# A change to a kernel

A Trainium2 kernel in Tile. Each change is traced through the code before it is run; then its result is given, and at the end why.

## The inputs

From the reference program:

~~~python
D_MODEL = 1024
BATCH = 1
SEQ = 128
DEPTH = 2
DEC_BATCH = 1
DEC_SEQ = 512
PAST_LEN = 128
GRID_W = 64
N_DIRS = 2
D_A = D_MODEL // 4
RW_HEAD = 64
H_A = D_A // RW_HEAD
LORA_W = 64
LORA_A = 64
LORA_G = 128
D_B = D_MODEL // 2
DIFF_DH = 64
H_B = D_B // (2 * DIFF_DH)
D_C = D_MODEL // 4
HY_ORDER = 2
HY_DIRS = 2
HY_BANDS = 16
HY_EMB = 1 + 2 * HY_BANDS
HY_FFN = 64
HY_TARGET = 1e-2
HY_SHORT_PCT = 0.3
HY_LONG_PCT = 1.5
D_FF = 4 * D_MODEL
ROPE_BASE = 10000.0
Q_BLOCK = 128
RMS_EPS = 1e-6
GN_EPS = 64e-5
COL_SIZES = (3 * D_A, 2 * LORA_W, 2 * LORA_A, LORA_G, D_B, D_B, D_B, 3 * D_C)
IN_COLS = sum(COL_SIZES)
kernel_name = 'hybrid_rwkv7_diffattn_hyena_dit_step'
_first_inputs = setup_inputs
_narrow_inputs = setup_inputs
~~~

The reference program's inputs, by name, type and shape:

~~~text
x_prompt: float32 [1, 128, 1024]
x_sample: float32 [1, 512, 1024]
state_rwkv: float32 [1, 2, 2, 4, 64, 64]
cache_k: float32 [1, 2, 128, 4, 2, 64]
cache_v: float32 [1, 2, 128, 4, 128]
c: float32 [1, 1024]
c_ctx: float32 [1024]
w_mod: float32 [2, 1024, 6144]
b_mod: float32 [2, 6144]
g_mix_pre: float32 [2, 1024]
g_mix_post: float32 [2, 1024]
g_ffn_pre: float32 [2, 1024]
g_ffn_post: float32 [2, 1024]
w_in: float32 [2, 1024, 3456]
rwkv_conv: float32 [2, 3, 768]
rwkv_w0: float32 [2, 2, 256]
rwkv_w2: float32 [2, 2, 64, 256]
rwkv_a0: float32 [2, 2, 256]
rwkv_a2: float32 [2, 2, 64, 256]
rwkv_g2: float32 [2, 128, 256]
rwkv_kk: float32 [2, 256]
rwkv_ka: float32 [2, 256]
rwkv_rk: float32 [2, 4, 64]
rwkv_ln_w: float32 [2, 256]
rwkv_ln_b: float32 [2, 256]
diff_lq1: float32 [2, 64]
diff_lk1: float32 [2, 64]
diff_lq2: float32 [2, 64]
diff_lk2: float32 [2, 64]
diff_subln: float32 [2, 128]
hy_conv_w: float32 [2, 3, 768]
hy_conv_b: float32 [2, 768]
hy_w1: float32 [2, 33, 64]
hy_b1: float32 [2, 64]
hy_freq: float32 [2, 64]
hy_w2: float32 [2, 64, 64]
hy_b2: float32 [2, 64]
hy_w3: float32 [2, 64, 1024]
hy_decay: float32 [2, 256]
hy_bias: float32 [2, 2, 256]
w_out: float32 [2, 1024, 1024]
w_ff1: float32 [2, 1024, 4096]
w_ff2: float32 [2, 4096, 1024]
~~~

## The kernel

This version passes the check below. Parts that the changes do not touch are left out, as marked.

~~~python
import math
from contextlib import ExitStack
import numpy as np
import concourse.bass as bass
import concourse.tile as tile
from concourse import mybir
F32 = mybir.dt.float32
F32R = mybir.dt.float32r
F16 = mybir.dt.float16
AF = mybir.ActivationFunctionType
ALU = mybir.AluOpType
AX = mybir.AxisListType
PSUM = bass.MemoryType.PSUM
P = 128
NL = 2
TL = 512
TC = 128
T = TL + TC
NT = T // P
D = 1024
KD = D // P
CW = math.exp(-0.5)
MAGIC = 1.5 * 2.0 ** 23
TWO_PI_HI = 6.28125
TWO_PI_LO = 2.0 * math.pi - 6.28125
V_GMP, V_GFP, V_RCONV, V_W0, V_A0, V_KK, V_KA, V_RK, V_LNW, V_LNB = 0, 8, 16, 34, 38, 42, 44, 46, 48, 50
V_HCONV, V_HCB, V_HBIAS, V_SUBLN, V_B1, V_FREQ, V_B2 = 52, 70, 76, 80, 81, 82, 83
NV = 84
def _round12(x):
    m, e = np.frexp(np.asarray(x, np.float64))
    return np.ldexp(np.rint(m * 4096.0) / 4096.0, e)
def _hl(c):
    h = _round12(c)
    return h.astype(np.float32), _round12(c - h).astype(np.float32)
def _consts():
# ... lines 36 to 59 left out
    cs = np.stack([np.tile(np.cos(ang), (2, 1)), np.tile(np.sin(ang) * sgn, (2, 1))], 1)
# ... lines 61 to 82 left out
    def pack(ms):
        out = []
        for m in ms:
            h, l = _hl(m)
            for q in (h, l):
                out.append(q.reshape(-1, P, q.shape[1]).transpose(1, 0, 2).reshape(P, -1))
        return np.ascontiguousarray(np.stack(out, 1).reshape(P, -1))
# ... lines 90 to 94 left out
class Net:
    def __init__(self, ctx, tc, I, O, dbg=None, nl=NL):
        self.ctx, self.tc, self.nc, self.I, self.O = ctx, tc, tc.nc, I, O
        self.dbg = dbg or {}
        self.nl = nl
        self.n = 0
        self.rr = self.nff = 0
    def psum(self, c, **kw):
        for nm, n in kw.items():
            self.n += 1
            setattr(self, nm, c.enter_context(self.tc.tile_pool(name=f"{nm}_{self.n}", bufs=n, space=PSUM,
                                                                reuse_waits="tile")))
    def sb(self, c, name, bufs, side=None):
        self.n += 1
        kw = {} if side is None else {"side": side}
        return c.enter_context(self.tc.tile_pool(name=f"{name}_{self.n}", bufs=bufs, reuse_waits="tile", **kw))
    def t(self, pool, shape, dt=F32, tag=None, nm=None, bufs=None):
        self.n += 1
        nm = nm or tag
        kw = {} if bufs is None else {"bufs": bufs}
        return pool.tile(shape, dt, name=f"{nm}_{self.n}", tag=tag, **kw)
    def split(self, h, l, src, he="v", le="v"):
        self.copy(he, h, src)
        eng = {"v": self.nc.vector, "g": self.nc.gpsimd}[le]
        eng.tensor_tensor(out=l, in0=src, in1=h.bitcast(F32), op=ALU.subtract)
    def copy(self, e, out, in_):
        if e == "a":
            self.nc.scalar.copy(out, in_)
        elif e == "v":
            self.nc.vector.tensor_copy(out, in_)
        else:
            self.nc.gpsimd.tensor_copy(out, in_)
    def pairA(self, dt, nm):
        x = self.t(self.pA, [P, 2, T], dt, "A", nm)
        return x[:, 0], x[:, 1]
    def pb2(self, nm="b2"):
        return self.t(self.b2, [P, 2, 512], F32, "b2", nm)
    def phz(self, nm="hz"):
        return self.t(self.hz, [P, 2, 512], F32, "hz", nm)
    def pb1(self, nm="b1"):
        return self.t(self.b1, [P, 512], F32, "b1", nm)
    def pc1(self, nm="c1"):
        return self.t(self.c1, [P, 512], F32, "c1", nm)
    def tr(self, out, in_):
        self.nc.tensor.transpose(out, in_, self.ident)
    def mm3(self, out, a, b, first, last):
        nc = self.nc
        nc.tensor.matmul(out, a[0], b[0], start=first, stop=False)
        nc.tensor.matmul(out, a[0], b[1], start=False, stop=False)
        nc.tensor.matmul(out, a[1], b[0], start=False, stop=last)
    def hl_tiles(self, pool):
        if pool is None:
            return self.t(self.pwh, [P, 1024], F32R, "wh"), self.t(self.pwl, [P, 1024], F32R, "wl")
        return tuple(self.t(pool, [P, 1024], F32R, tg) for tg in ("sh", "sl"))
    def load_w(self, src, pool=None):
        nc = self.nc
        r = self.t(self.pwr, [P, 1024], F32, "wr")
        nc.sync.dma_start(r, src)
        h, l = self.hl_tiles(pool)
        self.rr += 1
        self.split(h, l, r, he="a" if self.rr % 2 else "v", le="g" if self.rr % 3 == 0 else "v")
        return h, l
    def col(self, i, n=1, p0=0, p1=P):
        return self.vec[p0:p1, i:i + n]
    def setup(self):
        nc, tc, ctx, I = self.nc, self.tc, self.ctx, self.I
        ep = lambda *a, **k: ctx.enter_context(tc.tile_pool(*a, **k))
# ... lines 162 to 168 left out
        def cload(name, shape, dt=F32):
            x = self.t(pc, shape, dt, name)
            (nc.sync if dt == F32 else nc.gpsimd).dma_start(x, I["k_" + name])
            return x
# ... lines 173 to 196 left out
        nc, I = self.nc, self.I
# ... lines 198 to 222 left out
    def mod_bias(self, l, g, pool):
        bm = self.mt(pool, "mbias")
        self.nc.gpsimd.memset(bm, 0.0)
        for j in range(4):
            self.nc.sync.dma_start(bm[32 * j:32 * j + 2], self.I["bmod"][l, g, j])
        return bm
    def mod_group(self, l, g, pool, res, big=False):
        nc, I = self.nc, self.I
        bm = None
        ps = self.t(self.pm, [P, 512], F32, self.pmtag, "psmod")
# ... lines 233 to 259 left out
    def mt(self, pool, nm):
        return self.t(pool, [P, T], F32, "S", nm)[:, :512]
    def mod_cols(self, rows):
        ps = self.t(self.pm, [P, 512], F32, self.pmtag, "pscol")
        for q in range(4):
            self.tr(ps[:, q * P:(q + 1) * P], rows[:, q * P:(q + 1) * P])
        v = ps.rearrange("p (q j c) -> p j q c", q=4, j=4)
        return lambda j: lambda a: v[:, j + a, :, 0:2]
    def mod_scale(self, ps, gi, nm, vec):
        g = self.t(self.pl, [P, KD, 2], F32, nm)
        for a in range(2):
            gain = vec[:, gi + 4 * a:gi + 4 * a + 4].unsqueeze(2).to_broadcast([P, 4, 2])
            self.nc.vector.scalar_tensor_tensor(out=g[:, 4 * a:4 * a + 4], in0=ps(a), scalar=1.0, in1=gain,
                                                op0=ALU.add, op1=ALU.mult)
        return g
    def mod_shift(self, ps, nm):
        s = self.t(self.pl, [P, KD, 2], F32, nm)
        for a in range(2):
            self.nc.vector.tensor_copy(s[:, 4 * a:4 * a + 4], ps(a))
        return s
    def mod_rows(self, rows, js):
        d = self.t(self.pd, [2, 1024], F32, f"grow{self.n}")
        for a, j in enumerate(js):
            self.nc.sync.dma_start(d[:, a * 512:a * 512 + 512], rows[32 * j:32 * j + 2])
        return d
    def mod_gate(self, d, pool):
        out = []
        for c in range(2):
            g = self.t(pool, [P, 1024], F32, f"gate{c}", bufs=1)
            self.nc.sync.dma_start(g, d[c:c + 1].partition_broadcast(P))
            out.append(g.rearrange("p (a b) -> p a b", a=2))
        return out
    def mods(self, l, pool):
        rs = []
        yield from self.mod_group(l, 0, pool, rs)
        cols = self.mod_cols(rs[0])
        self.S1 = self.mod_shift(cols(0), "S1")
        self.G1 = self.mod_scale(cols(2), V_GMP, "G1", self.vecs[l])
        yield
    def mods_late(self, l, pool, out):
        rs = []
        yield from self.mod_group(l, 1, pool, rs, True)
        d1 = self.mod_rows(rs[0], (0, 1))
        S2 = self.mod_shift(self.mod_cols(rs[0])(2), "S2")
        yield
        yield from self.mod_group(l, 2, pool, rs, True)
        G2 = self.mod_scale(self.mod_cols(rs[1])(0), V_GFP, "G2", self.vecs[l])
        d2 = self.mod_rows(rs[1], (2, 3))
        out += [d1, S2, G2, d2]
        yield
    def rstd(self, pool, ss, n, eps, shape, nm="rstd"):
        r = self.t(pool, shape, F32, nm + "m")
        self.nc.gpsimd.tensor_scalar(out=r, in0=ss, scalar1=1.0 / n, scalar2=eps, op0=ALU.mult, op1=ALU.add)
        o = self.t(pool, shape, F32, nm)
        self.last_rstd = self.nc.gpsimd.tensor_tensor(
            out=o, in0=r, in1=self.mhalf[:shape[0]].to_broadcast(shape), op=ALU.pow).ins
        return o
    def denseA(self, src, act, apart=False):
        h, l = self.load_w(src)
        ps = self.pb2("psA")
        def mm(k, i, a, b, hf):
            self.nc.tensor.matmul(ps[:, hf, :320], (h, l)[a][:, k * P:(k + 1) * P],
                                  act[b][k][:, hf * 320:hf * 320 + 320],
                                  start=k == 0 and i == 0, stop=k == KD - 1 and i == 2)
# ... lines 324 to 334 left out
        return ps[:, :, :320]
    def denseB(self, pss, srcs, act, order=None, need=None):
        n = len(srcs)
        order = order or range(n)
        for q, i in enumerate(order):
            for k in (2 * i, 2 * i + 1) if need else ():
                need(k)
            w = self.load_w(srcs[i])
            for j in range(NT):
                self.pairs(pss[j], w, act, i, j, q == 0, q == n - 1)
    def pairs(self, ps, w, act, i, j, first, last):
        for kk in range(2):
            k = 2 * i + kk
            a = (act[0][k][:, j * P:(j + 1) * P], act[1][k][:, j * P:(j + 1) * P])
            b = (w[0][:, kk * 512:kk * 512 + 512], w[1][:, kk * 512:kk * 512 + 512])
            self.mm3(ps, a, b, first and kk == 0, last and kk == 1)
    def five(self):
        return [self.pc1("psB") for _ in range(NT)]
    def dense_apart(self, ws, act):
        n = len(ws)
        for j in range(NT):
            ps = self.pc1("psD")
            for i in range(n):
                self.pairs(ps, ws[i], act, i, j, i == 0, i == n - 1)
            yield j, ps
    def ff_load(self, sa, px):
        w = {"raw": self.t(self.pwr, [P, 1024], F32, "wr", "ffa")}
        self.nc.sync.dma_start(w["raw"], sa)
        self.ff_split(w, w["raw"], ("B11", "B21"), px)
        return w
    def ff_split(self, w, x, nm, px):
        h, l = self.hl_tiles(None if self.nff % 2 else px)
        self.nff += 1
        self.split(h, l, x, "a", "v")
        for i, n in enumerate(nm):
            w[n] = (h[:, i * 512:i * 512 + 512], l[:, i * 512:i * 512 + 512])
    def ff_load_rest(self, w, sb, px):
# ... lines 372 to 375 left out
        t4 = self.t(px, [P, 512], F32, "x4r", bufs=1)
        lo, hi = slice(0, 512), slice(512, 1024)
        sub = lambda o, x, y: nc.gpsimd.tensor_tensor(out=o, in0=x, in1=y, op=ALU.subtract)
        sub(t[:, hi], b[:, hi], b[:, lo])
# ... lines 380 to 387 left out
    def ff_prod(self, w, a):
        ps = self.pc1("psF")[:, :320]
        for i in range(4):
            self.mm3(ps, [x[:, i * P:i * P + P] for x in w], a[i], i == 0, i == 3)
        return ps
# ... lines 393 to 410 left out
    def ff_square(self, r, out):
        for i, (h, l) in enumerate(out):
            x = r[:, i].rearrange("p a t -> p (a t)")
            self.nc.vector.scalar_tensor_tensor(out=x, in0=x, scalar=0.0, in1=x, op0=ALU.max, op1=ALU.mult)
            self.split(h, l, x, "a", "v")
    def ff_pair(self, w, A, tmp, out):
# ... lines 417 to 419 left out
        add = lambda o, a, b, e=nc.vector, op=ALU.add: e.tensor_tensor(out=o, in0=a, in1=b, op=op)
        nc.scalar.copy(c12, self.ff_prod(w["B11"], A["A11"]))
        add(c11, c12, self.ff_prod(w["B21"], A["A12"]))
        nc.scalar.copy(c22, self.ff_prod(w["T1"], A["S1"]))
        add(c12, c12, self.ff_prod(w["T2"], A["S2"]))
        add(c21, c12, self.ff_prod(w["T3"], A["S3"]))
# ... lines 426 to 430 left out
    def ff_first(self, ys):
        A = {"A11": [], "A12": []}
        for y in ys:
            x = self.t(self.pA, [P, 2, 2, 320], F32R, "A", "ffA")
            self.split(x[:, 0], x[:, 1], y[:, :, :320], "a", "v")
            for b in range(2):
                A[("A11", "A12")[b]].append((x[:, 0, b], x[:, 1, b]))
        return A
    def ff_rest(self, ys, A, pool, tmp):
# ... lines 440 to 446 left out
        for i, y in enumerate(ys):
            if i % 2 == 0:
                t0 = tl(tmp, "f")
            x, t2 = t0[:, :, i % 2], tl(pool, "Ax")
            t2s.append(t2)
            self.split(x[:, 0], x[:, 1], y[:, 0, 320:], "a", "v")
            self.split(t2[:, 0, 0], t2[:, 1, 0], y[:, 1, 320:], "a", "v")
            A["A21"].append((x[:, 0], x[:, 1]))
            A["A22"].append((t2[:, 0, 0], t2[:, 1, 0]))
        for i, y in enumerate(ys):
            t1, t2 = tl(self.pA, "A"), t2s[i]
# ... lines 458 to 468 left out
            for n, x, q in (("S1", t1, 0), ("S2", t1, 1), ("S3", t2, 1), ("S4", t3, i % 2)):
                A[n].append((x[:, 0, q], x[:, 1, q]))
    def conv(self, u, w0, step, out, bias=None):
        nc = self.nc
        wm, wc, wp = (self.col(w0 + j * step) for j in range(3))
        if bias is None:
            nc.scalar.activation(out, u, AF.Copy, scale=wc)
        else:
            nc.scalar.activation(out, u, AF.Identity, scale=wc, bias=bias)
        for a, b in ((0, TL), (TL, T)):
            nc.vector.scalar_tensor_tensor(out=out[:, a + 1:b], in0=u[:, a:b - 1], scalar=wm, in1=out[:, a + 1:b],
                                           op0=ALU.mult, op1=ALU.add)
            nc.vector.scalar_tensor_tensor(out=out[:, a:b - 1], in0=u[:, a + 1:b], scalar=wp, in1=out[:, a:b - 1],
                                           op0=ALU.mult, op1=ALU.add)
    def h2(self, x):
        return x.rearrange("p (h n) -> p h n", h=2)
    def mm640(self, lhsT, rhs, parts=P):
        ps = self.phz("ps640")
        pairs = lhsT if isinstance(lhsT, list) else [(lhsT, rhs)]
        for hf in range(2):
            for i, (a, b) in enumerate(pairs):
                self.nc.tensor.matmul(ps[:parts, hf, :320], a, b[:, hf * 320:hf * 320 + 320],
                                      start=i == 0, stop=i == len(pairs) - 1)
        return ps[:parts, :, :320]
    def headscale(self, pool, sq, n, eps, fn):
        nc = self.nc
        ps = self.pb1("pshs")
        for j in range(NT):
            nc.tensor.matmul(ps[:, 2 * j:2 * j + 2], sq[:, j * P:(j + 1) * P], self.hsum, start=True, stop=True)
        m = self.t(pool, [P, 2 * NT], F32, "hsm")
        nc.vector.tensor_scalar(out=m, in0=ps[:, :2 * NT], scalar1=1.0 / n, scalar2=eps, op0=ALU.mult, op1=ALU.add)
        r = self.t(pool, [P, 2 * NT], F32, "hsr")
        nc.gpsimd.tensor_tensor(out=r, in0=m, in1=self.mhalf.to_broadcast([P, 2 * NT]), op=ALU.pow)
        rb = sq
        nc.vector.tensor_copy(rb.rearrange("p (j f) -> p j f", f=64), r.unsqueeze(2).to_broadcast([P, 2 * NT, 64]))
        yield
        for a, b in ((0, 384), (384, T)):
            ps = self.pb1("pshb")
            for j in range(a, b, P):
                self.tr(ps[:, j - a:j - a + P], rb[:, j:j + P])
            fn(slice(a, b), ps[:, :b - a])
            yield
    def attention(self, l, pool, head, fill, back):
        units = []
        stages = (self.at_scores, self.at_values, self.at_out)
        todo = [(h, j) for h in range(4) for j in range(NT)]
        nxt = head
        for n in range(len(todo) + 2):
            if n < len(todo):
                h, j = todo[n]
                if j == 0:
                    head = nxt
                    self.at_v(l, h, head)
                    head["yb"] = self.t(pool, [P, T], F32, "yb", bufs=1)
                if j == 2 and h < 3:
                    nxt = self.at_head(l, h + 1)
                units.append({"j": j, "h": h, "head": head})
            for k, f in enumerate(stages):
                if 0 <= n - k < len(todo):
                    f(units[n - k], pool)
            for _ in range(2):
                next(back, None)
            if n >= 16:
                next(fill, None)
        for _ in back:
            pass
        for _ in fill:
            pass
    def at_tile(self, nm):
        return self.t(self.pA, [P, 2, T], F32, "A", nm)
    def at_head(self, l, h):
        nc, I = self.nc, self.I
        rot = [(i + 16) % 32 for i in range(32)]
        kr = self.at_tile("kr").rearrange("p a t -> p (a t)")
        vq = self.at_tile("vq").rearrange("p a t -> p (a t)")
        nc.sync.dma_start(kr[:, TL:T], I["cache_kT"][l, h])
        nc.sync.dma_start(kr[:, T:T + TC], self.Qd[4 + h][:, TL:])
        nc.sync.dma_start(kr[:, T + TC:T + 2 * TC], self.Qd[h][:, TL:])
        q = vq[:, 768:]
        for isq in range(2):
            u, sh = (self.t(self.pS, [P, T], F32, "S", nm)[:, :TL] for nm in ("ql", "rsh"))
            nc.sync.dma_start(u, self.Qd[h if isq else 4 + h][:, :TL])
            nc.vector.stream_shuffle(sh, u, rot)
            nc.gpsimd.tensor_tensor(out=sh, in0=sh, in1=self.rope[:, 1], op=ALU.mult)
            nc.vector.tensor_tensor(out=u, in0=u, in1=self.rope[:, 0], op=ALU.mult)
            nc.vector.tensor_tensor(out=q if isq else kr[:, :TL], in0=u, in1=sh, op=ALU.add)
        return {"kr": kr, "vq": vq}
    def at_v(self, l, h, head):
        vt = head["vq"][:, :(NT + 1) * P].rearrange("p (j t) -> p j t", t=P)
        hs = slice(h * P, (h + 1) * P)
        self.nc.sync.dma_start(vt[:, :NT], self.Vd[:, :, hs])
        self.nc.sync.dma_start(vt[:, NT], self.I["cache_v"][l][:, hs])
        head["vt"] = vt
    def at_scores(self, u, pool):
        nc, H, j = self.nc, u["head"], u["j"]
        lat = j < 4
        nk = u["nk"] = T if lat else TC
        pm = []
        s = self.t(pool, [P, 2], F32, "asum")
        q = H["vq"][:, 768 + j * P:768 + (j + 1) * P] if lat else H["kr"][:, T + TC:T + 2 * TC]
        pss = [self.t(self.pss, [P, 1024], F32, "pss") for _ in range(2)]
        for a, b, o in ((0, TL, 0), (TL, T, TL)) if lat else ((T, T + TC, 0),):
            for m in range(2):
                r = slice(64 * m, 64 * m + 64)
                nc.tensor.matmul(pss[m][:, o:o + b - a], q[r], H["kr"][r, a:b], start=True, stop=True)
        for m in range(2):
            ps = pss[m]
            mn = self.t(pool, [P, 1], F32, "amin")
            nc.vector.tensor_reduce(out=mn, in_=ps[:, :nk], axis=AX.X, op=ALU.min)
            pe = self.t((self.pwh, self.pwl)[m], [P, 1024], F32, ("wh", "wl")[m], "pexp")[:, :T]
            nc.scalar.activation(pe[:, :nk], ps[:, :nk], AF.Exp, bias=mn, scale=-1.0, accum_out=s[:, m:m + 1])
            pm.append(pe)
        rc = self.t(pool, [P, 1], F32, "arec")
        nc.vector.reciprocal(rc, s[:, 1:2])
        cf = self.t(pool, [P, 1], F32, "acf")
        nc.vector.scalar_tensor_tensor(out=cf, in0=s[:, 0:1], scalar=rc, in1=self.nlam, op0=ALU.mult, op1=ALU.mult)
        e0 = u["e0"] = self.t(pool, [P, 1], F32, "ae0", bufs=4)
        nc.gpsimd.tensor_tensor(out=e0, in0=s[:, 0:1], in1=s[:, 0:1], op=ALU.mult)
        w = u["w"] = pm[0]
        nc.vector.scalar_tensor_tensor(out=w[:, :nk], in0=pm[1][:, :nk], scalar=cf, in1=w[:, :nk],
                                       op0=ALU.mult, op1=ALU.add)
    def at_values(self, u, pool):
        nc, w, nk, j = self.nc, u["w"], u["nk"], u["j"]
        wt = self.t(self.pwr, [P, 1024], F32, "wr", "awt")[:, :T]
        for i0 in range(0, nk, TL):
            w_ = min(TL, nk - i0)
            pst = self.pb1("pst")
            for i in range(w_ // P):
                self.tr(pst[:, i * P:(i + 1) * P], w[:, i0 + i * P:i0 + (i + 1) * P])
            self.copy("a" if i0 or j % 2 else "v", wt[:, i0:i0 + w_], pst[:, :w_])
        pso = self.t(self.pso, [P, 512], F32, "pso")[:, :P]
        for i in range(nk // P):
            v = u["head"]["vt"][:, (i if i < 4 else NT) if j < 4 else 4]
            nc.tensor.matmul(pso, wt[:, i * P:(i + 1) * P], v, start=i == 0, stop=i == nk // P - 1)
        o = u["o"] = self.t(pool, [P, P], F32, "ao")
        nc.scalar.copy(o, pso)
    def at_out(self, u, pool):
        nc, o, j, yb = self.nc, u["o"], u["j"], u["head"]["yb"]
        on = self.t(pool, [P, P], F32, "aon")
        ss = self.t(pool, [P, 1], F32, "ass")
        nc.scalar.activation(on, o, AF.Square, accum_out=ss)
        sm = self.t(pool, [P, 1], F32, "asm")
        nc.gpsimd.tensor_scalar(out=sm, in0=u["e0"], scalar1=128e-6, scalar2=ss, op0=ALU.mult, op1=ALU.add)
        r = self.t(pool, [P, 1], F32, "ars")
        nc.gpsimd.tensor_tensor(out=r, in0=sm, in1=self.mhalf, op=ALU.pow)
        nc.gpsimd.tensor_scalar(out=on, in0=o, scalar1=r, scalar2=None, op0=ALU.mult)
        psy = self.pb1("psy")[:, :P]
        self.tr(psy, on)
        nc.scalar.activation(yb[:, j * P:(j + 1) * P], psy, AF.Copy, scale=self.slw)
        if j == NT - 1:
            nc.sync.dma_start(self.Yd[2 + u["h"]], yb)
    def emit_mix(self, pool, mix, k):
        if k < 2:
            x = self.rw[k]["mix"]
            mix[0][k], mix[1][k] = x[:, 0], x[:, 1]
            return
        y = self.t(self.pwr, [P, 1024], F32, "wr", "ym")[:, :T]
        self.nc.sync.dma_start(y, self.Yd[k])
        x = self.t(pool, [P, 2, T], F32R, "M", bufs=6)
        self.split(x[:, 0], x[:, 1], y, "a", "g" if k % 3 == 2 else "v")
        mix[0][k], mix[1][k] = x[:, 0], x[:, 1]
        if "mix" in self.dbg:
            self.nc.sync.dma_start(self.dbg["mix"][k], y)
    @staticmethod
    def weave(*gens, back=None):
        gens = list(gens)
        while gens:
            for g in list(gens):
                try:
                    next(g)
                except StopIteration:
                    gens.remove(g)
            if back is not None:
                next(back, None)
    @staticmethod
    def mesh(*gens):
        gens = list(gens)
        while gens:
            for g in list(gens):
                try:
                    next(g)
                    yield
                except StopIteration:
                    gens.remove(g)
    @staticmethod
    def chain(*gens):
        for g in gens:
            yield from g
    def rw_operands(self, l, ur, pool, tmp):
        nc, I = self.nc, self.I
# ... lines 659 to 674 left out
        S = lambda nm: self.t(ptmp, [P, T], F32, "S", nm)
        self.rw = [{"ug": ug, "g2": g2} for _ in range(2)]
        def pair(nm):
            self.npair += 1
            if self.npair > 10:
                return self.t(self.pA, [P, 2, T], F32, "A", nm)
            return self.t(self.pA2, [P, 2, T], F32, "A2", nm)
        def start(p):
            w = self.rw[p]
            r, k, v = (ur[2 * i + p] for i in range(3))
            s = S("ksq")
            nc.scalar.activation(s, k, AF.Square, scale=self.col(V_KK + p))
            kk = S("kk")
            vt = self.t(pk, [P, T], F32, "vt")
            w.update(r=r, k=k, v=v, kk=kk, kds=self.t(pk, [P, T], F32, "bon"),
                     vt=vt.rearrange("p (j t) -> p j t", j=NT), s=[None] * 2, done=set())
            yield from self.headscale(psm, s, 0.25, 4e-12, lambda sl, bc: nc.vector.scalar_tensor_tensor(
                out=kk[:, sl], in0=k[:, sl], scalar=self.col(V_KK + p), in1=bc, op0=ALU.mult, op1=ALU.mult))
            yield from self.tokmajor(vt, v)
        def prep(p):
            return [self.rw_prep(l, p, d, self.rw[p], uw, ua, w2, a2, smask, S, pair, prw, psm) for d in range(2)]
        def tail(p):
            w = self.rw[p]
            toks = [pair("tok") for _ in range(2)]
            for d, tok in enumerate(toks):
                w["s"][d]["tok"] = tok.rearrange("p q (j t) -> p q j t", j=NT)
                for q in range(2):
                    yield from self.tokmajor(tok[:, q], w["s"][d]["BK"][:, q].rearrange("p j t -> p (j t)"))
            kds = w["bon"] = w["kds"]
            nc.vector.scalar_tensor_tensor(out=kds, in0=w["r"], scalar=self.col(V_RK + p), in1=kds,
                                           op0=ALU.mult, op1=ALU.mult)
            yield from self.each640([(self.bones, kds)], lambda sl, ps: nc.vector.tensor_tensor(
                out=kds[:, sl], in0=w["v"][:, sl], in1=ps, op=ALU.mult))
# ... lines 708 to 711 left out
    def rw_begin(self, pool, pG):
        nc = self.nc
        self.bp = [self.t(pool, [P, 2, 2, P], F32, f"bp{i}", bufs=1) for i in range(2)]
        for x in self.bp:
            nc.gpsimd.memset(x, 0.0)
        self.nbp = self.ng = 0
        def groups(p):
            ss = self.rw[p]["s"]
            g = [{"ent": [(ss[d], j) for j in ss[d]["order"][a:a + 2]]} for a in (0, 2) for d in range(2)]
            return g + [{"ent": [(ss[0], 4), (ss[1], 4)]}]
        self.gs = [groups(0), groups(1)]
        self.inv = [self.rw_inverse(G, pG, pool, i) for i, G in enumerate(self.gs[0] + self.gs[1])]
        for g in self.inv[:2]:
            for _ in range(2):
                next(g)
                yield
    def rw_scan(self, l, pool, pG, fin, back):
        nc = self.nc
        def one_dir(p, Gs, d):
            for G, idx in ((Gs[d], (0, 1)), (Gs[2 + d], (0, 1)), (Gs[4], (d,))):
                while "tf" not in G:
                    yield
                yield from self.rw_states(l, p, G, idx, w_[p]["vt"], w_[p]["y5"], w_[p]["done"], pool)
            ready[p] += 1
        def finish_when(p):
            while ready[p] < 2:
                yield
            yield from finish(p)
        def inv_at(g, tick):
            for _ in range(tick):
                yield
            yield from g
        def finish(p):
# ... lines 745 to 759 left out
            if "mix" in self.dbg:
                nc.sync.dma_start(self.dbg["mix"][p], yc)
        w_, ready = self.rw, [0, 0]
        for p in range(2):
            w_[p]["yacc"] = self.t(self.pS, [P, T], F32, "S", "yacc")
            w_[p]["y5"] = w_[p]["yacc"].rearrange("p (j t) -> p j t", j=NT)
        gs = self.gs
        actors = [one_dir(p, gs[p], d) for p in range(2) for d in range(2)]
        actors += [inv_at(g, max(4 * i - 2, 0)) for i, g in enumerate(self.inv)]
        self.weave(*actors, finish_when(0), finish_when(1), back=back)
        for _ in back:
            pass
    def each640(self, pairs, fn):
        for hf in range(2):
            sl = slice(hf * 320, hf * 320 + 320)
            ps = self.pb1("ps640")[:, :320]
            for i, (a, b) in enumerate(pairs):
                self.nc.tensor.matmul(ps, a, b[:, sl], start=i == 0, stop=i == len(pairs) - 1)
            fn(sl, ps)
            yield
    def rw_prep(self, l, p, d, w, tw, ua, w2, a2, smask, S, pair, pool, psm):
        nc, I = self.nc, self.I
        r, k, kk, kds = w["r"], w["k"], w["kk"], w["kds"]
        fs = slice(p * P, (p + 1) * P)
        v5 = lambda x: x.rearrange("p (j t) -> p j t", j=NT)
        ds_ = slice(64 * d, 64 * d + 64)
        sw, aa = S("sw"), S("aa")
        nc.scalar.activation(self.h2(sw), self.mm640(w2[ds_, fs], tw[ds_]), AF.Tanh, scale=0.5,
# ... lines 788 to 793 left out
        L = S("L")
# ... lines 795 to 808 left out
        ZR = pair("ZR")
        Z, R = ZR[:, 0], ZR[:, 1]
# ... lines 811 to 819 left out
        BK = pair("BK")
# ... lines 821 to 841 left out
        w["s"][d] = {"d": d, "order": order, "ZR": q4(ZR), "Z": v5(Z), "R": v5(R), "BK": q4(BK), "st": st, "cur": 0,
                "pmid": pmid, "pend": pend}
    def tokmajor(self, out, src):
        for a, b in ((0, 384), (384, T)):
            ps = self.pb1("pstr")
            for j in range(a, b, P):
                self.tr(ps[:, j - a:j - a + P], src[:, j:j + P])
            self.nc.scalar.copy(out[:, a:b], ps[:, :b - a])
            yield
    def bank4(self, pool, tag):
        return self.t(pool, [P, 512], F32, tag).rearrange("p (u t) -> p u t", u=4)
    def rw_inverse(self, G, pG, pool, ci):
# ... lines 854 to 880 left out
        H = lambda nm, bufs, dt=F16: self.t(pG, [P, 4, P], dt, nm, bufs=bufs)
# ... lines 882 to 890 left out
        ps = self.bank4(self.px, "px")
# ... lines 892 to 915 left out
        ps = self.bank4(self.px, "px")
# ... lines 917 to 920 left out
        ps = self.bank4(self.px, "px")
# ... lines 922 to 926 left out
    def rw_states(self, l, p, G, idx, vt, yacc, done, pool):
        nc, O = self.nc, self.O
        gb, gk, tf = G["gb"], G["gk"], G["tf"]
        for i in idx:
# ... lines 931 to 941 left out
            X = self.t(pool, [P, P], F32, "sX")
# ... lines 943 to 947 left out
            SA = self.t(pool, [P, P], F32, "sA")
# ... lines 949 to 985 left out
    def sinp(self, pool, out, x, shape):
        nc = self.nc
        q = self.t(pool, shape, F32, "hs", "hq")
        nc.vector.tensor_scalar(out=q, in0=x, scalar1=1.0 / (2.0 * math.pi), scalar2=MAGIC, op0=ALU.mult, op1=ALU.add)
        nc.vector.tensor_scalar(out=q, in0=q, scalar1=-MAGIC, scalar2=None, op0=ALU.add)
        nc.vector.scalar_tensor_tensor(out=x, in0=q, scalar=-TWO_PI_HI, in1=x, op0=ALU.mult, op1=ALU.add)
        nc.vector.scalar_tensor_tensor(out=x, in0=q, scalar=-TWO_PI_LO, in1=x, op0=ALU.mult, op1=ALU.add)
        nc.vector.tensor_scalar(out=x, in0=x, scalar1=3.14159250, scalar2=-3.14159250, op0=ALU.min, op1=ALU.max)
        nc.scalar.activation(out, x, AF.Sin)
    def filter_loads(self, tp, setup, between):
        nc, I = self.nc, self.I
# ... lines 997 to 1040 left out
    def filter_spectra(self, l, f, tp):
# ... lines 1042 to 1044 left out
        for o in range(2):
# ... lines 1046 to 1072 left out
            for cs, op in enumerate((ALU.add, ALU.subtract)):
# ... lines 1074 to 1081 left out
                F = self.t(tp, [P, 2, 512], F32, "hF", bufs=1)
# ... lines 1083 to 1104 left out
        nc.gpsimd.tensor_scalar(out=nrm[:, 4:], in0=nrm[:, 4:], scalar1=1.0 / 128, scalar2=None, op0=ALU.mult)
    def cload(self, pool, shape, src, tag, bufs):
        x = self.t(pool, shape, F32R, tag, bufs=bufs)
        self.nc.gpsimd.dma_start(x, src)
        return x
    def hyena_consts(self, pool):
        f = [self.cload(pool, [P, 1024], self.I["k_dftf"][:, i * 1024:(i + 1) * 1024], f"dftf{i}", 1) for i in range(4)]
        f = [x.rearrange("p (q k c) -> p q k c", q=2, k=2) for x in f]
        self.dftf = {(par, cs): f[2 * par + cs] for par in range(2) for cs in range(2)}
        c = self.cload(pool, [P, 1024], self.I["k_dftc"], "dftc", 1)
        self.dftc = c.rearrange("p (s q c) -> p s q c", s=4, q=2)
    def dft_piece(self, pool, src, par, cs):
        i = par * 2 + cs
        x = self.cload(pool, [P, 1024], self.I[src][:, i * 1024:(i + 1) * 1024], "dft", 4)
        return x.rearrange("p (q k c) -> p q k c", q=2, k=2)
    def long_conv(self, l, o, z, gate, pool, last=False):
        nc = self.nc
        nrm = self.nrm[l]
        H = lambda dt, nm: self.t(pool, [P, 512], dt, "H", nm, bufs=13)
        c2 = lambda x: x.rearrange("p (a c) -> p a c", c=256)
        F = []
# ... lines 1126 to 1145 left out
        Z = []
# ... lines 1147 to 1163 left out
        ps = self.pb1("psz")
# ... lines 1165 to 1168 left out
        def cmul(zr, zi, fr, fi, w):
            t1, t2, t3 = (c2(H(F32, "cm"))[:, :w] for _ in range(3))
            nc.vector.tensor_tensor(out=t1, in0=zr, in1=fr, op=ALU.mult)
            nc.gpsimd.tensor_tensor(out=t2, in0=zi, in1=fi, op=ALU.mult)
            nc.vector.tensor_tensor(out=t1, in0=t1, in1=t2, op=ALU.subtract)
            nc.vector.tensor_tensor(out=t3, in0=zr, in1=fi, op=ALU.mult)
            nc.gpsimd.tensor_tensor(out=zi, in0=zi, in1=fr, op=ALU.mult)
            nc.vector.tensor_tensor(out=t3, in0=t3, in1=zi, op=ALU.add)
            return t1, t3
# ... lines 1178 to 1189 left out
        cf = []
# ... lines 1191 to 1196 left out
        for ct in range(2):
            cs_ = slice(ct * P, (ct + 1) * P)
            ps = c2(self.pb1("psz"))
            for par in range(2):
                for cs in range(2):
                    h, lo = fold[par, cs]
                    m = im[par, cs]
                    for ft_ in range(2):
                        self.mm3(ps[:, par], (h[:, ft_, cs_], lo[:, ft_, cs_]), (m[:, 0, ft_], m[:, 1, ft_]),
                                 cs == 0 and ft_ == 0, cs == 1 and ft_ == 1)
            pc_ = self.pb1("psz")
            for cs in range(2):
                self.mm3(pc_[:, :TC], (cf[cs][0][:, cs_], cf[cs][1][:, cs_]),
                         (self.dftc[:, 2 + cs, 0], self.dftc[:, 2 + cs, 1]), cs == 0, cs == 1)
            cv = self.t(pool, [P, T], F32, "hz", bufs=3)
            nc.scalar.activation(cv, z[ct], AF.Copy, scale=self.col(V_HBIAS + 2 * o + ct))
            cc = o * 2 + ct
            cl = cv[:, :TL].rearrange("p (t r) -> p r t", r=2)
            nc.vector.scalar_tensor_tensor(out=cl, in0=ps, scalar=nrm[:, cc:cc + 1], in1=cl, op0=ALU.mult, op1=ALU.add)
            nc.vector.scalar_tensor_tensor(out=cv[:, TL:], in0=pc_[:, :TC], scalar=nrm[:, 4 + cc:5 + cc],
                                           in1=cv[:, TL:], op0=ALU.mult, op1=ALU.add)
            y = cv
            nc.vector.tensor_tensor(out=y, in0=gate[ct], in1=cv, op=ALU.mult)
            outs.append(y)
        return outs
    def hyena(self, l, x, pool):
        c = self.cload(pool, [P, 1024], self.I["k_dftc"], "dftc", 1)
        self.dftc = c.rearrange("p (s q c) -> p s q c", s=4, q=2)
        z1 = self.long_conv(l, 0, x[4:6], x[0:2], pool)
        z2 = self.long_conv(l, 1, z1, x[2:4], pool, True)
        for ct in range(2):
            self.nc.sync.dma_start(self.Yd[6 + ct], z2[ct])
    def postnorm(self, halves, x, gate, pool):
        nc = self.nc
        ss = self.t(pool, [P, 2], F32, "pss")
        ts = [self.t(pool, [P, 512], F32, "ptmp") for _ in range(2)]
        for i in range(2):
# ... lines 1234 to 1241 left out
    def norm_tok(self, x, out, pool, junk=None):
        nc = self.nc
        ss = self.t(pool, [P, 1], F32, "ss")
        nc.scalar.activation(out if junk is None else junk, x, AF.Square, accum_out=ss)
        r = self.rstd(pool, ss, D, 1e-6, [P, 1])
        nc.vector.tensor_scalar(out=out, in0=x, scalar1=r, scalar2=None, op0=ALU.mult)
    def act_tiles(self):
        x = [self.t(self.pA, [P, 2, T], F32R, "A", f"act{k}") for k in range(KD)]
        return [y[:, 0] for y in x], [y[:, 1] for y in x]
    def norm_raw(self, xn, j0, j1, G, S, ys):
        nc = self.nc
        a, b = j0 * P, j1 * P
        for i in range(4):
            for q in range(2):
                k = i + 4 * q
                y = ys[i][:, q]
                ps = self.pb1("pstr")
                for j in range(j0, j1):
                    self.tr(ps[:, j * P - a:j * P - a + P], xn[j][:, k * P:(k + 1) * P])
                c = int(j0 == 4)
                if c and q or not c and i % 2:
                    nc.vector.tensor_scalar(out=y[:, a:b], in0=ps[:, :b - a], scalar1=G[:, k, c:c + 1],
                                            scalar2=S[:, k, c:c + 1], op0=ALU.mult, op1=ALU.add)
# ... lines 1265 to 1267 left out
    def norm_feat(self, xn, j0, j1, G, S, act, pool, two=False):
# ... lines 1269 to 1271 left out
        for k in range(KD):
            ps = self.pb2("pstr")[:, 0] if two else self.pb1("pstr")
            for j in range(j0, j1):
                self.tr(ps[:, j * P - a:j * P - a + P], xn[j][:, k * P:(k + 1) * P])
            y = self.t(pool, [P, 384], F32, "hT") if two else self.t(pool, [P, 2, T], F32, "ym", "hT")[:, 0]
            m = min(b, TL) - a
            nc.scalar.activation(y[:, :m], ps[:, :m], AF.Identity, scale=G[:, k, 0:1], bias=S[:, k, 0:1])
            if b > TL:
                nc.vector.tensor_scalar(out=y[:, m:w], in0=ps[:, m:w], scalar1=G[:, k, 1:2], scalar2=S[:, k, 1:2],
                                        op0=ALU.mult, op1=ALU.add)
            self.split(act[0][k][:, a:b], act[1][k][:, a:b], y[:, :w], "a" if k % 2 else "v", "g" if k % 4 == 0 else "v")
    def prologue(self, xsrc, setup):
        nc = self.nc
        with ExitStack() as c:
            self.psum(c, b2=2, hz=1)
            ph = self.sb(c, "hf", 2, "right")
            pn = self.sb(c, "n", 2)
            px = self.sb(c, "nx", 5)
            self.pm, self.pmtag = self.b2, "b2"
            mods = self.mods(0, pn)
            nets = self.filter_loads(ph, setup, mods)
# ... lines 1293 to 1297 left out
            for j in range(NT):
                x = self.t(px, [P, D], F32, "xl")
                nc.sync.dma_start(x, xsrc[j])
                self.norm_tok(x, x, pn, self.t(px, [P, D], F16, "xj", bufs=1))
                xn.append(x)
                if j == 2:
                    with self.tc.issue_after(self.last_rstd):
# ... lines 1305 to 1315 left out
    def column(self, l, i, act, out, apart=False, scale=1.0):
        ps = self.denseA(self.I["w_in"][l, i], act, apart)
        self.nc.scalar.activation(self.h2(out), ps, AF.Copy, scale=scale)
        if "u" in self.dbg:
            self.nc.sync.dma_start(self.dbg["u"][i], out)
    def hyena_rwkv_columns(self, l, act, pR, ph, stack):
        hx = []
        for i in range(6):
# ... lines 1324 to 1326 left out
            self.conv(u, V_HCONV + i, 6, x, bias=self.col(V_HCB + i))
            hx.append(x)
        self.hyena(l, hx, self.sb(stack, "hy", 1))
        ur = [None] * 9
# ... lines 1331 to 1340 left out
    def qkv_columns(self, l, act, pv):
        nc, I, O = self.nc, self.I, self.O
        for h in range(4):
            for i in (4 + h, h):
                u = self.t(self.pS, [P, T], F32, "S")
                self.column(l, i, act, u, scale=-0.125 if i < 4 else 1.0)
                nc.sync.dma_start(self.Qd[i], u)
                if i >= 4:
                    nc.sync.dma_start(O["ck"][l, i - 4], u[:, TL:])
        self.rope = self.t(self.pS, [P, 2, TL], F32, "rope", bufs=1)
        nc.sync.dma_start(self.rope, I["k_rope"].rearrange("p (a b) -> p a b", a=2))
        head = self.at_head(l, 0)
        x, y = self.pb2("psB"), self.pb2("psB")
        pss = [x[:, 0], x[:, 1], y[:, 0], y[:, 1], self.phz("psB1")[:, 0]]
        self.denseB(pss, [I["w_v"][l, i] for i in range(4)], act)
        for j in range(NT):
            v = self.t(pv, [P, T], F32, "S", "vs")[:, :512]
            self.copy("v" if j % 2 else "a", v, pss[j])
            nc.sync.dma_start(self.Vd[:, j], v)
            if j == 4:
                nc.sync.dma_start(O["cv"][l], v)
        return head
    def layer(self, l, act, xsrc, xdst):
        nc, tc, I, O = self.nc, self.tc, self.I, self.O
        self.vec = self.vecs[l]
        last = l == self.nl - 1
        self.nlam, self.slw, self.omka, self.hb, self.hka = self.sm[l]
        dram = lambda nm, shape: self.t(self.pd, shape, F32, f"{nm}{l}")
        self.Yd = [dram(f"mix{i}_", [P, T]) for i in range(KD)]
        self.Qd = [dram(f"qk{i}_", [P, T]) for i in range(8)]
        x1d = dram("x1_", [NT, P, D])
        self.Vd = dram("v_", [P, NT, 512])
        late = []
        cR, c = ExitStack(), ExitStack()
        self.pS = self.sb(c, "q", 4, "right")
        pR = self.sb(cR, "ur", 9, "right")
        with ExitStack() as c1:
            self.psum(c1, b2=2, hz=1)
            with ExitStack() as ch:
                ur = self.hyena_rwkv_columns(l, act, pR, self.sb(ch, "hx", 1), ch)
            self.pA2 = self.sb(c, "ra", 10)
            prw = self.sb(c, "rw", 2)
            pk = self.sb(c, "rk", 2)
            ptmp, psm = self.sb(cR, "rt", 7, "right"), self.sb(cR, "rv", 2, "right")
            for _ in self.rw_operands(l, ur, (pk, prw), (ptmp, psm)):
                pass
            head0 = self.qkv_columns(l, act, ptmp)
        cR.close()
        prs, prg = self.sb(c, "rs", 2, "right"), self.sb(c, "rg", 2, "right")
        with ExitStack() as ca:
            self.psum(ca, pss=2, pm=1, pso=1)
            self.pmtag = "pm"
            self.attention(l, self.sb(ca, "at", 2), head0, self.rw_begin(prs, prg), self.mods_late(l, self.pS, late))
        with c:
            self.psum(c, px=3, pq=2, pm=1)
            self.pmtag = "pm"
            self.rw_scan(l, prs, prg, self.sb(c, "rf", 1), iter(()) if last else self.mods(l + 1, self.pS))
        d1, S2, G2, d2 = late
        with ExitStack() as c0:
            self.psum(c0, c1=6)
            pacc = self.sb(c0, "acc", 1, "right")
            acc = [self.t(pacc, [P, D], F32, f"acc{j}") for j in range(NT)]
            pm = self.sb(c0, "nm", 2, "right")
            pwx = self.sb(c0, "wx", 2, "right")
            with ExitStack() as c:
                pM = self.sb(c, "M", 1)
                pw = self.sb(c, "w4", 2)
                px = self.sb(c, "x", 3)
                gate = self.mod_gate(d1, px)
                mix = [[None] * KD, [None] * KD]
                pss = self.five()
                self.denseB(pss, [I["w_out"][l, 0, i] for i in range(4)], mix, (1, 2, 3, 0),
                            lambda k: self.emit_mix(pM, mix, k))
                for j in range(NT):
                    self.copy("a", acc[j][:, :512], pss[j])
                ws = [self.load_w(I["w_out"][l, 1, i], pw if i < 2 else None) for i in range(4)]
                for j, ps in self.dense_apart(ws, mix):
                    x = self.t(px, [P, D], F32, "x")
                    nc.sync.dma_start(x, xsrc[j])
                    self.postnorm([acc[j][:, :512], ps], x, gate[j == 4], pm)
                    nc.sync.dma_start(x1d[j], x)
                    if "x1" in self.dbg:
                        nc.sync.dma_start(self.dbg["x1"][j], x)
                    self.norm_tok(x, acc[j], pm)
                    if j == 2:
                        ys = [self.t(self.pA, [P, 2, T], F32, "A", "yr") if i < 2 else
                              self.t(pm, [P, 2, T], F32, "ym", "yr") for i in range(4)]
                        self.norm_raw(acc, 0, 3, G2, S2, ys)
                        A = self.ff_first(ys)
            last_norm = self.last_rstd
# ... lines 1431 to 1436 left out
            for ch in range(4):
# ... lines 1438 to 1449 left out
                for p in range(len(f), 4):
                    f.append(fresh())
                    q = 4 * ch + p
                    w = self.ff_load(wsrc(q)[0], pwx)
# ... lines 1454 to 1456 left out
                    else:
                        self.ff_load_rest(w, wsrc(q)[1], pwx)
                    self.ff_pair(w, A, pm, parts(f[p]))
                fs = [x for y in f for x in y]
                fh, fl = [x[:, 0] for x in fs], [x[:, 1] for x in fs]
# ... lines 1462 to 1465 left out
                for hf in range(2):
                    src = [I["w_ff2"][l, ch, hf, i] for i in range(4)]
                    hs = slice(hf * 512, hf * 512 + 512)
                    if ch < 3 or hf == 0:
                        pss = self.five()
                        self.denseB(pss, src, (fh, fl))
                        for j in range(NT):
                            if ch == 0:
                                self.copy("a", acc[j][:, hs], pss[j])
                            else:
                                nc.vector.tensor_tensor(out=acc[j][:, hs], in0=pss[j], in1=acc[j][:, hs], op=ALU.add)
            if not last:
                act = self.act_tiles()
            ws = [self.load_w(x, pwx if i < 2 else px) for i, x in enumerate(src)]
            for j, ps in self.dense_apart(ws, (fh, fl)):
                x = self.t(px, [P, D], F32, "x")
                nc.sync.dma_start(x, x1d[j])
                a = acc[j][:, 512:]
                nc.vector.tensor_tensor(out=a, in0=ps, in1=a, op=ALU.add)
                self.postnorm([acc[j][:, :512], a], x, gate[j == 4], pm)
                nc.sync.dma_start(xdst[j], x)
                if not last:
                    self.norm_tok(x, acc[j], pm)
                    if j == 2:
                        self.norm_feat(acc, 0, 3, self.G1, self.S1, act, pm)
            if not last:
                self.norm_feat(acc, 3, 5, self.G1, self.S1, act, pm)
        return act
    def run(self):
        setup = self.setup()
        next(setup)
        x0 = self.I["x"]
        xs = [x0] + [self.t(self.pd, [NT, P, D], F32, f"x2_{l}") for l in range(self.nl - 1)] + [self.O["y"]]
        self.Fd = [self.t(self.pd, [2, 2, P, 1280], F32, f"spec{l}") for l in range(self.nl)]
        act = self.prologue(x0, setup)
        for l in range(self.nl):
            act = self.layer(l, act, xs[l], xs[l + 1])
_COLS_A = list(range(1152, 2176)) + list(range(0, 1152)) + list(range(2688, 3456))
def _arrays(inp):
    A = np.ascontiguousarray
# ... lines 1506 to 1521 left out
    def cols(x):
        return x.reshape(NL, -1, P).transpose(0, 2, 1)
    def pad(x):
        return np.concatenate([x, np.zeros_like(x)], 1)[:, :, None]
# ... lines 1526 to 1545 left out
_OUTS = {"y": (NT, P, D), "stT": (NL, 2, 2, P, 64), "ck": (NL, 4, P, P), "cv": (NL, P, 512)}
def _results(o):
    y = o["y"].reshape(T, D)
    st = o["stT"].reshape(NL, 2, 4, 64, 64).transpose(0, 1, 2, 4, 3)[None]
    ck = o["ck"].reshape(NL, 4, 2, 64, P).transpose(0, 4, 1, 2, 3)[None]
    cv = o["cv"].reshape(NL, P, 4, P)[None]
    A = np.ascontiguousarray
    return A(y[None, TL:]), A(y[None, :TL]), A(st), A(ck), A(cv)
def kernel(**inputs):
    import concourse.bacc as bacc
    from concourse.bass_utils import run_bass_kernel_spmd
    arrays = _arrays(inputs)
    nc = bacc.Bacc("TRN2", target_bir_lowering=False, num_devices=1)
    I = {k: nc.dram_tensor(f"in_{k}_dram", v.shape, mybir.dt.from_np(v.dtype), kind="ExternalInput").ap()
         for k, v in arrays.items()}
    O = {k: nc.dram_tensor(f"out_{k}_dram", s, F32, kind="ExternalOutput").ap() for k, s in _OUTS.items()}
    with tile.TileContext(nc, schedule_with_timeline_sim=True) as tc, ExitStack() as ctx:
        Net(ctx, tc, I, O).run()
    r = run_bass_kernel_spmd(nc, [{f"in_{k}_dram": v for k, v in arrays.items()}], core_ids=[0])
    return _results({k: r.results[0][f"out_{k}_dram"] for k in _OUTS})
~~~

## The check

Each version is built for the chip and then run in the instruction-level simulator with its race detector on. The run must end, and the outputs must be finite and agree with the reference within bounds. A version can fail by a data race, a semaphore race, a deadlock, NaN or inf, wrong values, a read of memory that it has not written, or a refusal by the build. The simulator fills memory that was never written with NaN and refuses most reads of bytes that still belong to an earlier tile. Tile gives a tile its slot at its first write; tiles of one tag take their slots in the order in which the code first writes them, while other ready work may be reordered; a deadlock over slots is found when the kernel is built. The race detector takes semaphore waits and drains, with what follows from them, as order. Queue order serves between TensorE's matmuls and transposes, except in the row-tile case below; on another engine it does not order a compute instruction's write after an earlier compute instruction's read, whatever the distance. It also counts as data races, when nothing orders them, two engines on one PSUM bank and 32-partition quadrant, reads included; two matmuls from different row tiles of one tiling mode into one bank and quadrant; and two Pool instructions in which different Q7 cores both read or both write the same 16 partitions, the cores being counted from each operand's start partition. A wait on an engine's compute instruction covers its earlier compute instructions. Most reads of SBUF or PSUM bytes last written under another tensor's name are refused, padding included.

## Change 1, to the kernel above

~~~diff
--- before.py
+++ after.py
@@ -513,6 +513,7 @@
         stages = (self.at_scores, self.at_values, self.at_out)
         todo = [(h, j) for h in range(4) for j in range(NT)]
         nxt = head
+        self.scores = self.t(self.pss, [P, 2560], F32, "pss")
         for n in range(len(todo) + 2):
             if n < len(todo):
                 h, j = todo[n]
@@ -522,7 +523,7 @@
                     head["yb"] = self.t(pool, [P, T], F32, "yb", bufs=1)
                 if j == 2 and h < 3:
                     nxt = self.at_head(l, h + 1)
-                units.append({"j": j, "h": h, "head": head})
+                units.append({"n": n, "j": j, "h": h, "head": head, "ps": self.scores[:, 1280 * (n % 2):1280 * (n % 2) + 1280]})
             for k, f in enumerate(stages):
                 if 0 <= n - k < len(todo):
                     f(units[n - k], pool)
@@ -566,10 +567,13 @@
         pm = []
         s = self.t(pool, [P, 2], F32, "asum")
         q = H["vq"][:, 768 + j * P:768 + (j + 1) * P] if lat else H["kr"][:, T + TC:T + 2 * TC]
-        pss = [self.t(self.pss, [P, 1024], F32, "pss") for _ in range(2)]
-        for a, b, o in ((0, TL, 0), (TL, T, TL)) if lat else ((T, T + TC, 0),):
+        pss = [u["ps"][:, T * m:T * m + T] for m in range(2)]
+        for i in range(2 if lat else 1):
             for m in range(2):
                 r = slice(64 * m, 64 * m + 64)
+                c = (TL, 3 * P)[m] if u["n"] % 2 == 0 else (2 * P, P)[m]
+                a, b = ((0, c), (c, T))[i] if lat else (T, T + TC)
+                o = a if lat else 0
                 nc.tensor.matmul(pss[m][:, o:o + b - a], q[r], H["kr"][r, a:b], start=True, stop=True)
         for m in range(2):
             ps = pss[m]
@@ -590,13 +594,11 @@
     def at_values(self, u, pool):
         nc, w, nk, j = self.nc, u["w"], u["nk"], u["j"]
         wt = self.t(self.pwr, [P, 1024], F32, "wr", "awt")[:, :T]
-        for i0 in range(0, nk, TL):
-            w_ = min(TL, nk - i0)
-            pst = self.pb1("pst")
-            for i in range(w_ // P):
-                self.tr(pst[:, i * P:(i + 1) * P], w[:, i0 + i * P:i0 + (i + 1) * P])
-            self.copy("a" if i0 or j % 2 else "v", wt[:, i0:i0 + w_], pst[:, :w_])
-        pso = self.t(self.pso, [P, 512], F32, "pso")[:, :P]
+        pst = u["ps"][:, :nk]
+        for i in range(nk // P):
+            self.tr(pst[:, i * P:(i + 1) * P], w[:, i * P:(i + 1) * P])
+        self.copy("a" if j % 2 else "v", wt[:, :nk], pst)
+        pso = self.pb1("pso")[:, :P]
         for i in range(nk // P):
             v = u["head"]["vt"][:, (i if i < 4 else NT) if j < 4 else 4]
             nc.tensor.matmul(pso, wt[:, i * P:(i + 1) * P], v, start=i == 0, stop=i == nk // P - 1)
@@ -1388,7 +1390,7 @@
         cR.close()
         prs, prg = self.sb(c, "rs", 2, "right"), self.sb(c, "rg", 2, "right")
         with ExitStack() as ca:
-            self.psum(ca, pss=2, pm=1, pso=1)
+            self.psum(ca, pss=1, pm=1)
             self.pmtag = "pm"
             self.attention(l, self.sb(ca, "at", 2), head0, self.rw_begin(prs, prg), self.mods_late(l, self.pS, late))
         with c:
~~~

### Trace

1. The diff, hunk by hunk.
- `attention` start: one tile `self.scores`, `[P, 2560]` F32, pool `pss`, tag "pss".
- `units.append`: each unit gains `n` and `ps`, a 1280-column half chosen by `n % 2`.
- `at_scores`: `pss[m]` becomes a 640-column slice of the half; the key split point `c` depends on `m` and on the parity of `n`.
- `at_values`: the transposes go into `u["ps"][:, :nk]` instead of `pb1` tiles, with one copy instead of two; `pso` moves to `pb1`.
- `layer`: `pss=2, pm=1, pso=1` becomes `pss=1, pm=1`.

2. Space. 2560 × 4 = 10240 bytes per partition, exactly 5 banks of 2048. Before: pss 2 × 4096 bytes = 4 banks, pm 1, pso 1, so 6. After: 5 + 1 = 6. The other phases also use 6 beside the `b1` pool (`b2=2, hz=1` is 4 + 2; `px=3, pq=2, pm=1` is 6; `c1=6`), so the total is unchanged. No space refusal.

3. Do removed names survive elsewhere? `self.pso` appears only in `at_values`, now replaced by `self.pb1("pso")`. `self.pss` is used only in `attention` now. `u["n"]` and `u["ps"]` are set before the stages run. This closes.

4. Does any matmul output cross a bank? Bank boundaries lie at columns 512, 1024, 1536 and 2048.
- Even n, m=0: base 0, c=512. Chunks 0–511 (bank 0) and 512–639 (bank 1).
- Even n, m=1: base 640, c=384. Chunks 640–1023 (bank 1) and 1024–1279 (bank 2).
- Odd n, m=0: base 1280, c=256. Chunks 1280–1535 (bank 2) and 1536–1919 (bank 3).
- Odd n, m=1: base 1920, c=128. Chunks 1920–2047 (bank 3) and 2048–2559 (bank 4).
Every chunk lies in one bank and is at most 512 wide. For j=4 the single 128-wide chunk starts at 0, 640, 1280 or 1920 and ends at 127, 767, 1407 or 2047; none crosses. The deliberate table of `c` is right for this rule.

5. Are the right keys used? Latent: `(0, c)` then `(c, T)` with `o = a`, so 640 columns are filled in order for both m. Context: keys `(T, T + TC)` at o=0, read as `ps[:, :nk]` with nk=128. All bytes read by `tensor_reduce` and `activation` are written first under the name of this tile. Values are as before.

6. Do the two maps share a bank, and from which row tiles? The rows are `r = slice(64 * m, 64 * m + 64)`, so `q[r]` and `H["kr"][r, a:b]` start at partition 0 for m=0 and at 64 for m=1. Both are K=64 matmuls with 128 output columns: one tiling mode, two different row tiles. Run n=0, j=0 (latent):
- i=0, m=0: rows 0–63, columns 0–511, bank 0.
- i=0, m=1: rows 64–127, columns 640–1023, bank 1.
- i=1, m=0: rows 0–63, columns 512–639, bank 1.
- i=1, m=1: rows 64–127, columns 1024–1279, bank 2.
The second and third are adjacent TensorE instructions, from different row tiles, into bank 1, on all 128 output partitions and so all four quadrants.

7. Does something order those two? They write disjoint columns of one tile and neither reads the other's output, so no data dependency passes through another engine. Both are TensorE instructions, and for that pair the framework supplies queue order only. The Trainium skill's PSUM page says that row tiles, unlike column tiles, may not reach one bank at the same time, that software has to synchronise them, and that such writes were measured to raise the collision error. The check likewise excludes row tiles from queue order. A wait of the third on the DMA that fills `kr[:, TL:T]` would concern that load, not completion of the second matmul. Their columns being disjoint does not help, since the conflict goes by bank and quadrant.

8. How did the earlier code stand here? `pss = [self.t(self.pss, [P, 1024], F32, "pss") for _ in range(2)]` gave m=0 and m=1 separate two-bank tiles, so the row tiles never met in a bank. The new slices remove that separation.

9. A middle trip, n=7 (h=1, j=2, odd): i=0, m=1 writes 1920–2047 in bank 3 from rows 64–127; next i=1, m=0 writes 1536–1919 in bank 3 from rows 0–63. The same adjacent pair. The last scoring trip, n=19, has j=4: one chunk per map, 1280–1407 in bank 2 and 1920–2047 in bank 3, different banks. Context units therefore escape within themselves; the 16 latent units per layer do not.

10. Across units bank 2 is shared too: an even unit's m=1 writes 1024–1279 and the odd unit's m=0 writes 1280–1535. Waits on the even unit's readers of bank 2 would cover this, since the tracker serializes engines on one bank of a tensor: `tensor_reduce` and `activation` read the even m=1 region after its matmul, and the odd unit's PE write waits for those reads. Any pair of PE against ACT or DVE in banks 1–3 is serialized in the same way. This one closes.

11. Transposes in place. `at_values` for unit n-1 is emitted after `at_scores` of unit n, into the other half, and before `at_scores` of n+1 reuses the half. They overwrite columns 0–639 of the half after its exp reads, through which `w` was formed. Blocks of 128 at bases 0 or 1280 never straddle a bank. Nothing accumulates there, so cleared has_written bits cost nothing. They are K=128, a different mode from the scores. The single copy spans two or three banks' worth of boundary reads, in PSUM-to-SBUF fp32, legal for ScalarE and VectorE.

12. Correction to step 11: the copied 640 columns lie in exactly two banks, 0–1 or 2–3. The finding does not change.

13. `pso` in `pb1`: it accumulates alone in a one-bank tile, is copied to `o`, then freed; `psy` is a separate tile read by one activation. Neither is held across a need for another, so no slot cycle shows. The uses of the `b1` pool inside `rw_inverse` are left out and not judged.

14. Weighing. Space, chunk bounds, values and reuse order close. The fault is in step 6: each latent unit puts matmuls from row tiles 0 and 64 into bank 1 or 3, adjacent and with queue order only. It occurs at the very first attention unit of layer 0, and even reordering by the scheduler would leave the pair without a wait. The forecast is that the race detector reports a PSUM bank conflict between the two score matmuls.

Verdict before the run: it fails with a data race (chance of passing: 4 in 100).

### Result

The version failed with a data race.

~~~text
PsumBankConflict: PSUM bank conflict (core 0): PE WRITE(pss_811_3774) and the earlier PE WRITE(pss_811_3774) both use PSUM bank 1, partitions 0-31, and nothing orders them: the earlier instruction is PE instruction #1916 and engine PE is only synchronized with PE instructions through #1914. PSUM collision: two Tensor Engine matmuls from different row tiles (stationary operands at SBUF partitions 64 and 0, tiling mode 64x128) write the same PSUM bank quadrant (partitions 0-127 and 0-127) without ordering. The PE array runs different row tiles of one tiling mode concurrently; on trn2 this is NRT error 1004 (PSUM_COLLISION) at 4 or more fp32 columns per matmul and silently wrong sums at 1-2 columns.
Prior Instruction I-3780 :  PE Matmult out=[dt.float32@pss_811_3774_set+640:[[2560, 128], [1, 384]]] in=[dt.float32@kr_780_3572_set+81920:[[1280, 64], [1, 384]], dt.float32@vq_781_3573_set+82688:[[1280, 64], [1, 128]]] start_tensor_calc=True stop_tensor_calc=True tile_size=(64, 128) tile_position=(64, 0) 
Current Instruction I-3781 :  PE Matmult wait:S[DMAHW3_49]>=240 out=[dt.float32@pss_811_3774_set+512:[[2560, 128], [1, 128]]] in=[dt.float32@kr_780_3572_set+512:[[1280, 64], [1, 128]], dt.float32@vq_781_3573_set+768:[[1280, 64], [1, 128]]] start_tensor_calc=True stop_tensor_calc=True tile_size=(64, 128) tile_position=(0, 0) 
~~~

## Trying a fix

Trace step 6 found this. I-3780 (position (64, 0), offset 640, 384 columns) and I-3781 (position (0, 0), offset 512, 128 columns) are its second and third chunks in bank 1; I-3781 waits only on DMAHW3_49. The maps need separate banks within a unit; bank 2 may be shared across units, whose readers order it.

~~~diff
--- before.py
+++ after.py
@@ -524,5 +524,5 @@
                 if j == 2 and h < 3:
                     nxt = self.at_head(l, h + 1)
-                units.append({"n": n, "j": j, "h": h, "head": head, "ps": self.scores[:, 1280 * (n % 2):1280 * (n % 2) + 1280]})
+                units.append({"n": n, "j": j, "h": h, "head": head, "ps": self.scores[:, T * (n % 2):T * (n % 2) + 3 * T]})
             for k, f in enumerate(stages):
                 if 0 <= n - k < len(todo):
@@ -568,9 +568,9 @@
         s = self.t(pool, [P, 2], F32, "asum")
         q = H["vq"][:, 768 + j * P:768 + (j + 1) * P] if lat else H["kr"][:, T + TC:T + 2 * TC]
-        pss = [u["ps"][:, T * m:T * m + T] for m in range(2)]
+        pss = [u["ps"][:, 2 * T * m:2 * T * m + T] for m in range(2)]
         for i in range(2 if lat else 1):
             for m in range(2):
                 r = slice(64 * m, 64 * m + 64)
-                c = (TL, 3 * P)[m] if u["n"] % 2 == 0 else (2 * P, P)[m]
+                c = (TL, 2 * P)[m] if u["n"] % 2 == 0 else (3 * P, P)[m]
                 a, b = ((0, c), (c, T))[i] if lat else (T, T + TC)
                 o = a if lat else 0
~~~

Map 0 takes columns 0-639 and 640-1279, map 1 takes 1280-1919 and 1920-2559; cuts at 512, 1024, 1536 and 2048 keep chunks in one bank. Only bank 2 sees both row tiles, from units of opposite parity, with the reduce and exp reads between. Space stays five banks, and odd transposes at 640 straddle nothing. The risk is a missing cross-column wait in bank 2, or a fault hidden in the in-place transposes; passing is likely. Chance of passing: 82 in 100.

The patched version passed the check.

The run confirms that keeping the two maps out of each other's banks within a unit clears the conflict, and that the in-place transposes pass; it was not run on a chip. The patch cures the fault and keeps `pss=1` and the five banks. In exchange, units of opposite parity now share banks 1, 2 and 3, where they shared only bank 2. The three edits were tested together.

## Why change 1 failed

The deciding rule is in the message and in the Trainium skill's PSUM page: different row tiles may not write one bank and quadrant at once, and software must order them. Before the change, a separate two-bank tile per map protected the interleaved loop.

A chip is at risk too: both writes are wider than the 4 columns at which that page reports error 1004.

The trace in hindsight. Step 6 decided it: it lists the adjacent pair that the message prints. Step 7 gives the rule and foresees that a DMA wait on the third matmul would not help, which the printed `wait:S[DMAHW3_49]>=240` bears out. Step 11 says wrongly that the copy spans "two or three banks' worth"; step 12 corrects it to two. The bank bounds of step 4, the odd-unit pair of step 9 and the two-bank count of step 12 recount correctly. Steps 3 and 13 rest partly on left-out uses. The failing run settles the pair in bank 1 and stops before the bank 3 pair of step 9. The patched version passes with bank 2 still shared across units, as step 10 argues, and with the in-place transposes of step 11, though on the new column layout.

To carry over. When per-row-tile PSUM tiles are packed into one tile, map every matmul's output columns to 2 KiB banks along with its operand start partition. Two row tiles of one tiling mode in one bank and quadrant need an ordering beyond the TensorE queue, even on disjoint columns.
